# A change to a kernel

A Trainium2 kernel in raw Bass. Each change is traced through the code before it is run; then its result is given, and at the end why.

## The inputs

From the reference program:

~~~python
D_MODEL = 1024
BATCH = 1
SEQ = 256
DEPTH = 1
D_MIX = D_MODEL
D_CONF = D_MIX // 4
D_ATT = D_MIX // 4
D_SC = D_MIX // 4
D_POOL = D_MIX - D_CONF - D_ATT - D_SC
HEAD_DIM = 64
N_ATT_HEADS = D_ATT // HEAD_DIM
CONF_KERNEL = 31
SC_KERNEL = 3
POOL_WINDOWS = (2, 4, 8, 16)
N_POOL_GROUPS = len(POOL_WINDOWS)
POOL_GROUP_DIM = D_POOL // N_POOL_GROUPS
D_FF = 4 * D_MODEL
D_PLE = 256
Q_BLOCK = 128
EPS = 1e-6
SPLITS = (2 * D_CONF, D_ATT, D_ATT, D_ATT, N_ATT_HEADS, D_SC, D_SC, D_SC, D_POOL)
D_IN = sum(SPLITS)
SPLIT_IDX = tuple(int(s) for s in np.cumsum(SPLITS)[:-1])
DEPTH_2 = 2
N_EVEN = (DEPTH_2 + 1) // 2
N_ODD = DEPTH_2 // 2
ROPE_THETA = 10000.0
MLA_HEADS = 8
MLA_Q_LORA = 384
MLA_KV_LORA = 256
MLA_NOPE = 64
MLA_ROPE = 32
MLA_V = 64
DIFF_HEADS = 4
DIFF_HD = 64
DIFF_V = 2 * DIFF_HD
A_IN = MLA_Q_LORA + MLA_KV_LORA + MLA_ROPE + 2 * DIFF_HEADS * 2 * DIFF_HD + DIFF_HEADS * DIFF_V
A_MIX = MLA_HEADS * MLA_V + DIFF_HEADS * DIFF_V
SSM_HEADS = 8
def setup_inputs(seed=0):
    out = dict(first_inputs(seed))
    for name, value in second_inputs(seed + 1).items():
        if name != "x":
            out[name + "_2"] = value
    return out
def setup_inputs(seed=0):
    import zlib
    import numpy as np
    out = dict(_drawn_inputs(seed))
    spreads = {}
    factors = {'b_forget': 8.0,
     'conf_ln_g': 2.872,
     'conf_ln_b': 7.677,
     'pool_scale': 2.773,
     'g_ple_pre': 5.235,
     'a_q_norm_2': 8.0,
     'a_kv_norm_2': 8.0,
     'a_lq1_2': 5.757,
     'a_lk1_2': 200.0,
     'a_subln_2': 9.11,
     's_conv_b_2': 6.762,
     's_d_2': 200.0,
     's_norm_2': 39.65,
     'h_g_norm_2': 72.714,
     'h_lower_bound_2': 8.0,
     'norm_ffn_2': 5.936,
     'a_lq2_2': 5.433,
     'a_lk2_2': 4.901,
     's_dt_bias_2': 8.0,
     's_a_log_2': 8.0}
    for name, (base, spread) in spreads.items():
        noise = np.random.default_rng([zlib.crc32(name.encode()), seed]).standard_normal(out[name].shape)
        drawn = base * np.exp(spread * noise) if base else spread * noise
        out[name] = jnp.asarray(drawn.astype(out[name].dtype))
    for name, factor in factors.items():
        out[name] = (out[name] * factor).astype(out[name].dtype)
    return out
~~~

## The kernel

This version passes the check below. Parts that the changes do not touch are left out, as marked.

~~~python
from contextlib import ExitStack
import numpy as np
import concourse.bass as bass
from concourse import mybir
ALU = mybir.AluOpType
ACT = mybir.ActivationFunctionType
F32 = mybir.dt.float32
F32R = mybir.dt.float32r
BF16 = mybir.dt.bfloat16
I32 = mybir.dt.int32
AX = mybir.AxisListType.X
EPS = 1e-6
# ... lines 13 to 16 left out
SCN = 11136
LEVELS = [64, 32, 16, 8, 4, 2, 1]
# ... lines 19 to 26 stand in the diff
_at = 0
for _n, _c in P_COLS:
# ... lines 29 to 31 left out
STEPS = {
    "act_first": ("act_hs act_first_high act_forget_probs act_pool_out act_short_tap act_masks act_sigmoid act_q act_k act_v act_pool_v act_short_h act_pool_diff act_forget_exp "
# ... lines 34 to 40 stand in the diff
                  "dve_forget_inverse dve_short_in dve_short_tap dve_short_out "
# ... lines 42 to 48 stand in the diff
    "dve_gates": "dve_embed dve_p_low dve_softplus dve_tap dve_sum",
    "pe_first": ("pe_forget pe_band pe_forget_logits pe_forget_turned pe_forget_mixed pe_conf_mean pe_conf_variance "
# ... lines 51 to 58 left out
    def up(self, name, *step):
        s, by = STEPS_OF.get(name, name), 16 if name.startswith("dma") else 1
        n = self.now.get(s, 0) + by
        self.now[s] = n
        assert self.value.setdefault((name, step), n) == n, (name, step)
        return self.semaphore(s), by
    def at(self, name, *step):
        return self.semaphore(STEPS_OF.get(name, name)), self.value[name, step] if self.filled else 1
# ... lines 67 to 74 left out
HALF = (slice(0, 512), slice(512, 1024))
def tokens(tb):
    return slice(128 * tb, 128 * tb + 128)
def program(nc, D, out):
    with ExitStack() as ctx:
        def sb(name, shape, dt=F32):
            return ctx.enter_context(nc.sbuf_tensor(name, shape, dt))
# ... lines 82 to 87 left out
        up, at = tally.up, tally.at
        ps = [ctx.enter_context(nc.psum_tensor(f"ps{i}", [128, 512], F32)) for i in range(8)]
        cst = sb("cst", [128, C_N])
# ... lines 91 to 96 stand in the diff
        xh, xl = (xhl[:, :, i, :] for i in range(2))
        hs = sb("hs", [128, 2, 1024])
        hsf = hs[:, :, :].rearrange("p a b -> p (a b)")
        junk = sb("junk", [128, 1024])
        raw = [sb(f"raw{i}", [128, 2048]) for i in range(NRAW)]
        wh, wl = (sb(n, [128, NW, 2048], F32R) for n in ("wh", "wl"))
        at_f = nc.sbuf_base
        fh = sb("fh", [128, 3, 512], F32R)
        fl = sb("fl", [128, 3, 512], F32R)
        fh_f, fl_f = (nc.alloc_sbuf_tensor_at(f"fs{i}", [128, 1536], F32, offset=at_f + 6144 * i) for i in range(2))
        f6, l6 = (y[:, :, :].rearrange("p a (k n) -> p (a k) n", k=2) for y in (fh, fl))
# ... lines 108 to 113 stand in the diff
        phl = [nc.alloc_sbuf_tensor_at(f"ph{i}", [128, 2, 256], F32R, offset=at_s + 4 * (2560 + 512 * i)) for i in range(2)]
        def P(name, i=0, n=1):
            return prm[:, P_AT[name] + i:P_AT[name] + i + n]
# ... lines 117 to 131 left out
        sc = Scratch()
        wf = sc(8, 36)
        band = sc(4, 2, 256)
# ... lines 135 to 162 left out
        sc = Scratch()
# ... lines 164 to 179 left out
        sc = Scratch()
# ... lines 181 to 191 left out
        ST2 = fh_f[:, 0:512].rearrange("p (a b) -> p a b", a=4)
        hm = fh_f[:, 512:1536].rearrange("p (a b) -> p a b", a=8)
# ... lines 194 to 200 stand in the diff
        Eb = xff[:, 512:1280].rearrange("p (a b) -> p a b", a=2)
        Mb = xff[:, 1280:2048].rearrange("p (a b) -> p a b", a=2)
# ... lines 203 to 205 left out
        def slot(src, kt, n):
            slots.append((src, kt, n))
# ... lines 208 to 216 left out
        S = {}
# ... lines 218 to 259 left out
            return i % NW == NW - 1
# ... lines 261 to 267 stand in the diff
               6: ((5, 2), (7, 1)), 7: ((7, 6), (0, 2))}
        TURN = {0: ((0, 1), (2, 3)), 1: ((4, 5), (6, 0)), 2: ((7, 2), (4, 5)), 3: ((6, 0), (6, 0)), 4: ((1, 0), (4, 2)),
                5: ((6, 5), (6, 5)), 6: ((6, 0), (5, 2))}
        LAST = {1: S["out"][0], 2: DOWN["ff"][15], 3: S["gate"][3], 4: S["aout"][1], 5: DOWN["f0"][10], 6: S["sout"][3],
# ... lines 272 to 293 left out
        def tensor(e):
            def mm(o, a, b, start, stop):
                return e.matmul(o, a, b, start=start, stop=stop, skip_group_check=True)
# ... lines 297 to 318 left out
            def feat_parts(i, banks):
# ... lines 320 to 322 left out
                for t in range(2):
                    c = slice(128 * t, 128 * t + 128)
# ... lines 325 to 327 left out
                        e.wait_ge(*halves_ready(i))
                    for k in range(kt):
                        d = mm(ps[banks[t]][:, 0:256], wL[:, k, c], xh[:, k, :], False, k == kt - 1)
                d.then_inc(*up("pe_slot", i))
            def tok(i, outs, tb, k0=0, first=True, final=True, x=(xh, xl), x_low=None):
                wH, wL = weight(i)
                kt, s = slots[i][1], tokens(tb)
                if tb == 0:
                    e.wait_ge(*at("act_high", i))
                for o, c in outs:
                    for k in range(kt):
                        mm(o, x[0][:, k0 + k, s], wH[:, k, c], first and k == 0, False)
                if x_low:
                    e.wait_ge(*x_low)
                for o, c in outs:
                    for k in range(kt):
                        mm(o, x[1][:, k0 + k, s], wH[:, k, c], False, False)
                if tb == 0:
                    e.wait_ge(*halves_ready(i))
                for o, c in outs:
                    for k in range(kt):
                        d = mm(o, x[0][:, k0 + k, s], wL[:, k, c], False, final and k == kt - 1)
                if tb == 1:
                    d.then_inc(*up("pe_slot", i))
                return d
            def tok_pair(i, bank, tb, early=False, x_low=None, between=(None, None)):
# ... lines 354 to 372 left out
                if x_low:
                    e.wait_ge(*x_low)
# ... lines 375 to 381 left out
                for k in range(8 - tb):
                    d = mm(both, xh[:, k, s], wL[:, k, :, :], False, k == 7)
                if tb == 1:
                    for j in (i, i + 1):
                        d = mm(o[:, place(i, j)], xh[:, 7, s], weight(j)[1][:, 7, :], False, True)
                        d.then_inc(*up("pe_slot", j))
                return d
            def sums(n, tb):
# ... lines 390 to 396 stand in the diff
                    d.then_inc(*up("pe_turned", n, tb, c))
            def project(n, sl, i, tb, order, x_low=None):
                tok(sl[i], sums(n, tb), tb, 2 * i, i == order[0], False, x_low=x_low)
            def project_half(n, sl, i, tb, half, x_low=None):
                s, c, o = tokens(tb), HALF[half], ps[ACC[n][tb][half]][:, :]
                wH, wL = weight(sl[i])
                if (tb, half) == (0, 0):
                    e.wait_ge(*at("act_high", sl[i]))
                for k in range(2):
                    mm(o, xh[:, 2 * i + k, s], wH[:, k, c], False, False)
                if x_low:
                    e.wait_ge(*x_low)
                for k in range(2):
                    mm(o, xl[:, 2 * i + k, s], wH[:, k, c], False, False)
                if (tb, half) == (0, 0):
                    e.wait_ge(*halves_ready(sl[i]))
                for k in range(2):
                    d = mm(o, xh[:, 2 * i + k, s], wL[:, k, c], False, k == 1)
                d.then_inc(*(up("pe_slot", sl[i]) if (tb, half) == (1, 1) else up("pe_sums", n, tb, half)))
            def project_end(n, sl, tb, half, order, x_low=None):
                s, c, o = tokens(tb), HALF[half], ps[ACC[n][tb][half]][:, :]
                for i in order[2:]:
                    wH, wL = weight(sl[i])
                    if (tb, half) == (0, 0):
                        e.wait_ge(*at("act_high", sl[i]))
                    for x in (xh, xl):
                        if x is xl and i == order[2] and x_low:
                            e.wait_ge(*x_low)
                        for k in range(2):
                            mm(o, x[:, 2 * i + k, s], wH[:, k, c], False, False)
                    if (tb, half) == (0, 0):
                        e.wait_ge(*halves_ready(sl[i]))
# ... lines 429 to 446 left out
            def first_mixer():
# ... lines 448 to 544 left out
                sl, order = S["out"], (3, 2, 1, 0)
# ... lines 546 to 581 left out
            def ffn(l):
# ... lines 583 to 687 left out
            def gate():
                bank, order = ((4, 5), (6, 0)), (0, 1, 2, 3)
                e.wait_ge(*at("dve_p_low"))
                d = tok(S["proj"], [(ps[bank[0][c]][:, :], HALF[c]) for c in range(2)], 0, x=phl)
                d.then_inc(*up("pe_proj"))
                norm_turn(2, 0)
                tok(S["proj"], [(ps[bank[1][c]][:, :], HALF[c]) for c in range(2)], 1, x=phl)
                e.wait_ge(*at("act_xh", 2, 0, 1))
                for i in order[:3]:
                    project(3, S["gate"], i, 0, order, at("dve_xl", 2, 0, 1) if i == order[0] else None)
                e.wait_ge(*at("act_embed", 0, 1))
                norm_turn(2, 1)
                for half in range(2):
                    project_half(3, S["gate"], 3, 0, half)
                e.wait_ge(*at("act_xh", 2, 1, 1))
                for i in order[:3]:
                    project(3, S["gate"], i, 1, order, at("dve_xl", 2, 1, 1) if i == order[0] else None)
                project_half(3, S["gate"], 3, 1, 0)
# ... lines 706 to 708 left out
            def wide(n, names, banks):
                todo = [(name, i) for name in names for i in range(2)]
                e.wait_ge(*at("act_xh", n, 0, 1))
                for tb in range(2):
                    for name, i in todo:
# ... lines 714 to 717 left out
                        d = tok(S[name][i], [(ps[banks[name][tb]][:, :], slice(0, 512))], tb, 4 * i, i == 0, i == 1,
                                x_low=at("dve_xl", n, tb, 1) if (name, i) == todo[0] else None)
                        if tb == 0 and i == 1:
                            d.then_inc(*up("pe_wide", name))
                    if tb == 0:
                        e.wait_ge(*at("act_xh", n, 1, 1))
            def attention():
# ... lines 725 to 874 left out
                sl, order = S["aout"], (2, 3, 0, 1)
# ... lines 876 to 890 left out
                for i in (2, 3):
                    project(4, sl, i, 1, order)
                norm_turn(4, 0)
                e.wait_ge(*at("dve_mix2_low", 1, 1))
                project(4, sl, 0, 1, order)
                for half in range(2):
# ... lines 897 to 906 stand in the diff
                    feat(S["hf"][i], ps[3 + i])
                for i in range(4):
                    if i == 1:
                        e.wait_ge(*at("dve_dt_cumulated"))
                        for tb in range(2):
                            d = turn(ps[0][:, 128 * tb:128 * tb + 128], T2[:, tokens(tb)])
# ... lines 913 to 916 left out
                def score(n, x, y):
                    for tb in range(2):
                        o, c = ps[LEVEL_BANK[n][tb]], tokens(tb)
                        if n == 8:
                            e.wait_ge(*at("act_hq", 1))
# ... lines 922 to 1024 left out
                sl, order = S["sout"], (0, 1, 2, 3)
# ... lines 1026 to 1048 left out
        def scalar(e):
            squares = []
            def square(step, src, acc, scale):
# ... lines 1052 to 1055 left out
                e.activation(junk[:, 512 * i:512 * i + n], src, ACT.Square, scale=scale, accum_out=acc).then_inc(
                    *up("act_square", *step))
            high = [0]
            def highs(upto):
                while high[0] <= min(upto, len(slots) - 1):
# ... lines 1061 to 1063 left out
                        e.wait_ge(*at("pe_slot", i - NW))
                    e.activation(high_of(i), raw_of(i), ACT.Copy).then_inc(*up("act_high", i))
# ... lines 1066 to 1074 stand in the diff
                for c in range(2):
                    if n == 0:
                        e.wait_ge(*at(f"dma_h{tb}"))
                    else:
                        e.wait_ge(*at("dve_h", n, tb, c))
                    square(("norm", n, tb, c), h[:, tb, HALF[c]], st[:, 3 * tb + c:3 * tb + c + 1], 1.0 / 32)
            def post_squares(n, tb):
                for c in range(2):
                    if n < 3:
                        e.wait_ge(*sums_ready(n, tb, c))
                        src = ps[ACC[n][tb][c]][:, :]
                    else:
                        e.wait_ge(*at("dve_embed", tb, c))
                        src = e0[:, tb, HALF[c]]
                    square(("post", n, tb, c), src, st[:, 6 + 3 * tb + c:7 + 3 * tb + c], 1.0 / 32)
            def softplus(who, x, a, u, w, l, between=None):
# ... lines 1091 to 1093 left out
                e.activation(u, a, ACT.Exp, scale=-1.0).then_inc(*up("act_softplus", who, "exp"))
# ... lines 1095 to 1101 left out
                e.activation(w, l, ACT.Exp, scale=-1.0).then_inc(*up("act_softplus", who, "inverse"))
            def tap(k):
# ... lines 1104 to 1107 left out
                e.activation(cacc[:, 1, :] if k == 0 else tap_ring[:, k % 6, :], upad[:, 1, k:k + 256], ACT.Identity,
                             scale=P("dw", TAPS + k)).then_inc(*up("act_tap", k))
# ... lines 1110 to 1253 left out
            def ffn(l):
# ... lines 1255 to 1305 left out
            def gate():
                def embed(tb):
                    e.wait_ge(*(at("pe_slot", S["proj"]) if tb else at("pe_proj")))
                    for c in range(2):
                        e.activation(e0[:, tb, HALF[c]], ps[((4, 5), (6, 0))[tb][c]][:, :], ACT.Copy).then_inc(
                            *up("act_embed", tb, c))
                def sigmoids(tb):
                    for c in range(2):
                        e.wait_ge(*sums_ready(3, tb, c))
                        e.activation(sgm[:, tb, HALF[c]], ps[ACC[3][tb][c]][:, :], ACT.Sigmoid).then_inc(*up("act_gate", tb, c))
# ... lines 1316 to 1332 left out
                sigmoids(1)
# ... lines 1334 to 1341 stand in the diff
                e.wait_ge(*at("pool_zero_q"))
                for j in range(2):
                    for tb in range(2):
                        s, v = tokens(tb), ps[((3, 7), (1, 2))[j][tb]][:, :].rearrange("p (k n) -> p k n", k=4)
                        e.wait_ge(*at("pe_roped", j, tb))
                        if j == 0:
                            for i in range(2):
                                r = slice(64 * i, 64 * i + 64)
                                e.activation(dqm.rearrange("p (k i) n -> p k i n", i=2)[r, :, i, s], v[r], ACT.Copy).then_inc(
                                    *up("act_dq", tb, i))
                        else:
                            e.activation(dkT[:, :, s], v, ACT.Copy).then_inc(*up("act_dk", tb))
# ... lines 1354 to 1357 left out
                for tb in range(2):
                    for c in range(2):
                        e.activation(lat[:, tb, 336 * c:336 * c + 336], ps[((4, 5), (6, 0))[tb][c]][:, 0:336], ACT.Copy).then_inc(
# ... lines 1361 to 1365 left out
                def map_exp(i):
                    c, o = 64 + 6 * (i % 5), ps[LOGIT_BANK[i]]
                    scale = 96.0 ** -0.5 if i >= 8 else 0.125
# ... lines 1369 to 1397 left out
                def map_back(i):
                    for tb in range(2):
                        e.wait_ge(*at("pe_back", i, tb))
                        e.activation(xf[:, 4 + i // 2, tokens(tb)], ps[BACK_BANK[i][tb]][:, 0:128], ACT.Identity,
                                     scale=P("subln")).then_inc(*up("act_back", i, tb))
# ... lines 1403 to 1481 left out
            def recurrent():
                e.wait_ge(*at("dve_bound"))
# ... lines 1484 to 1489 stand in the diff
                def hi_copy(tb):
                    e.wait_ge(*(at("pe_slot", S["hi"][1]) if tb else at("pe_wide", "hi")))
                    e.activation(hiv[:, tb, :], ps[(7, 1)[tb]][:, :], ACT.Copy).then_inc(*up("act_hi", tb))
# ... lines 1493 to 1500 left out
                e.activation(st[R, 61:62], P("alog")[R], ACT.Exp).then_inc(*up("act_rate"))
                softplus("dt", *(dr[R, i, :] for i in range(4)), junk[R, 0:256])
                for i in range(2):
                    v = ps[3 + i][:, :].rearrange("p (t n) -> p t n", t=2)
                    e.wait_ge(*at("pe_slot", S["hf"][i]))
                    e.activation(G[:, 2 * i:2 * i + 2, :], v, ACT.Sigmoid).then_inc(*up("act_forget", i))
                    e.activation(hk[:, 2 * i:2 * i + 2, :], v, ACT.Sigmoid, scale=-1.0).then_inc(*up("act_keys", i))
                    highs(S["hf"][i] + 4)
                e.wait_ge(*at("dve_floor"))
                e.activation(lg, G, ACT.Ln).then_inc(*up("act_log_forget"))
                def conv_silu(i):
                    for t in (2 * i, 2 * i + 1):
                        e.wait_ge(*at("dve_conv", t))
                        e.activation(xb[:, t, :], xb[:, t, :], ACT.Silu, bias=P("cb", t)).then_inc(*up("act_xb", t))
                for i in range(4):
                    e.wait_ge(*at("pe_slot", S["xbc"][i]))
                    e.activation(xf[:, 2 * i:2 * i + 2, :], ps[XBC_BANK[i]][:, :].rearrange("p (t n) -> p t n", t=2),
                                 ACT.Copy).then_inc(*up("act_xbc", i))
# ... lines 1519 to 1599 left out
        def vector(e):
            low = [0]
            def lows(upto):
                while low[0] <= min(upto, len(slots) - 1):
                    i = low[0]
                    e.wait_ge(*at("act_high", i))
                    e.tensor_tensor(low_of(i), raw_of(i), high_of(i).bitcast(F32), ALU.subtract).then_inc(*up("dve_lo", i))
# ... lines 1607 to 1617 left out
            def low_part(t0, t1, tb):
                s = tokens(tb)
                return e.tensor_tensor(xl[:, t0:t1, s], xf[:, t0:t1, s], xh[:, t0:t1, s].bitcast(F32), ALU.subtract)
            def gained(t0, m, tb, bank, gain):
                return e.tensor_tensor(xf[:, t0:t0 + m, tokens(tb)], ps[bank][:, 0:128 * m].rearrange("p (k n) -> p k n", k=m),
                                       gain.unsqueeze(2).to_broadcast([128, m, 128]), ALU.mult)
            def norm_mean(n, tb):
                e.wait_ge(*at("act_square", "norm", n, tb, 1))
                e.tensor_scalar(st[:, 3 * tb + 2:3 * tb + 3], st[:, 3 * tb:3 * tb + 1], st[:, 3 * tb + 1:3 * tb + 2], EPS,
# ... lines 1627 to 1649 stand in the diff
                        e.wait_ge(*at("act_gate", tb, c))
                        e.tensor_tensor(e0[:, tb, HALF[c]], e0[:, tb, HALF[c]], sgm[:, tb, HALF[c]], ALU.mult).then_inc(
# ... lines 1652 to 1660 left out
                for c in range(2):
                    x = e0[:, tb, HALF[c]] if n == 3 else ps[ACC[n][tb][c]][:, :]
                    e.tensor_tensor(hs[:, tb, HALF[c]], x, ROW[n][:, HALF[c]], ALU.mult).then_inc(*up("dve_post", n, tb, c))
                e.wait_ge(*at("pool_rstd", "post", n, tb))
                for c in range(2):
                    e.wait_ge(*at("dve_post", n, tb, c))
                    e.scalar_tensor_tensor(h[:, tb, HALF[c]], hs[:, tb, HALF[c]], r, h[:, tb, HALF[c]], ALU.mult,
                                           ALU.add).then_inc(*up("dve_h", n, tb, c))
            def residual(n, tb):
                for c in range(2):
                    e.wait_ge(*sums_ready(n, tb, c))
                    e.tensor_tensor(h[:, tb, HALF[c]], h[:, tb, HALF[c]], ps[ACC[n][tb][c]][:, :], ALU.add).then_inc(
                        *up("dve_h", n, tb, c))
            def softplus(who, x, a, u, w, l, between=None):
# ... lines 1675 to 1679 left out
                e.tensor_tensor(a, u, a, ALU.subtract).then_inc(*up("dve_softplus", who, "lost"))
# ... lines 1681 to 1690 left out
            def first_mixer():
# ... lines 1692 to 1699 left out
                            e.wait_ge(*at("dve_tap", k - 1))
                            e.scalar_tensor_tensor(o, x, w, o, ALU.mult, ALU.add).then_inc(*up("dve_tap", k))
# ... lines 1702 to 1710 stand in the diff
                    e.wait_ge(*(at("act_high", 0) if t else at("act_first_high")))
                    e.tensor_tensor(z, x, y.bitcast(F32), ALU.subtract).then_inc(*(up("dve_lo", 0) if t else up("dve_first_low")))
# ... lines 1713 to 1724 left out
                e.tensor_scalar(fx, ps[6][R, 0:256], P("bf")[R], -1.0, ALU.add, ALU.mult).then_inc(
# ... lines 1726 to 1789 left out
                        e.scalar_tensor_tensor(scv[:, t, :], cpad[:, t, k:k + 256], P("sc", 3 * t + k), scv[:, t, :], ALU.mult,
                                               ALU.add).then_inc(*up("dve_short_tap", t, k))
# ... lines 1792 to 1822 left out
            def ffn(l):
# ... lines 1824 to 1873 left out
                for j in range(head, n):
# ... lines 1875 to 1893 left out
                    e.tensor_tensor(fl[:, j % 3, :], fb[:, j % 2, :], fh[:, j % 3, :].bitcast(F32), ALU.subtract).then_inc(
                        *up("dve_hidden_low", l, j))
                    if l == "ff" and j == n - 4:
                        e.wait_ge(*at("act_p_high"))
                        e.tensor_tensor(phl[1][:, :, :], pT, phl[0][:, :, :].bitcast(F32), ALU.subtract).then_inc(
                            *up("dve_p_low"))
                lows(down[n - 1] + 1)
            def gate():
# ... lines 1902 to 1914 left out
                norm_scale(3, 0)
                low_half(S["dq"][1], 0)
                norm_low(3, 0)
# ... lines 1918 to 1925 stand in the diff
                def rope(key, dst, src, tb, nh, half, a):
# ... lines 1927 to 1929 left out
                    x1, x2 = src[:, :, 0:half], src[:, :, half:2 * half]
# ... lines 1931 to 2058 left out
                def mix_low(i):
                    t0 = (0, 2, 4, 6)[i]
                    for tb in range(2):
                        e.wait_ge(*at("act_part_high", 4, i, tb))
                        low_part(t0, t0 + 2, tb).then_inc(*up("dve_mix2_low", i, tb))
# ... lines 2064 to 2088 left out
                norm_scale(4, 1)
            def between():
# ... lines 2091 to 2098 stand in the diff
                norm_mean(5, 1)
                lows(S["hi"][1])
                norm_scale(5, 1)
# ... lines 2102 to 2107 stand in the diff
                    *up("dve_softplus", "dt", "x"))
                lows(S["hi"][1] + 4)
                softplus("dt", *(dr[R, i, :] for i in range(4)), junk[R, 0:256])
                e.wait_ge(*at("act_rate"))
                e.wait_ge(*at("dve_softplus", "dt", "y"))
                e.tensor_scalar(dr[R, 1, :], dr[R, 0, :], st[R, 61:62], -1.0, ALU.mult, ALU.mult).then_inc(*up("dve_dt_rate"))
                e.memset(dr[R, 2, :], 1.0).then_inc(*up("dve_dt_ones"))
                e.wait_ge(*at("pool_zero_dt"))
                e.wait_ge(*at("dve_dt_rate"))
                e.wait_ge(*at("dve_dt_ones"))
                e.tensor_tensor_scan(T2[R, :], dr[R, 2, :], dr[R, 1, :], 0.0, ALU.mult, ALU.add).then_inc(*up("dve_dt_sum"))
                e.tensor_copy(T2[32:40, :], dr[R, 0, :]).then_inc(*up("dve_dt_cumulated"))
                e.memset(ones, 1.0).then_inc(*up("dve_ones"))
                e.wait_ge(*at("act_bound", 1))
                for i in range(2):
                    for t in (2 * i, 2 * i + 1):
                        e.wait_ge(*at("act_forget", i))
                        e.tensor_scalar(G[:, t, :], G[:, t, :], st[:, 16 + t:17 + t], st[:, 8 + t:9 + t], ALU.mult,
                                        ALU.add).then_inc(*up("dve_forget_gate", t))
                    if i == 1:
                        e.wait_ge(*at("dve_forget_gate", 3))
                        e.tensor_scalar(G, G, 1e-18, None, ALU.max).then_inc(*up("dve_floor"))
                    for t in (2 * i, 2 * i + 1):
                        e.wait_ge(*at("act_keys", i))
# ... lines 2132 to 2137 left out
                        e.tensor_scalar(xb[:, t, :], xf[:, t, :], P("cw", 4 * t + 3), None, ALU.mult).then_inc(
                            *up("dve_conv_tap", t, 3))
                        for k in (2, 1):
                            e.wait_ge(*at("dve_conv_tap", t, k + 1))
                            e.scalar_tensor_tensor(xb[:, t, 3 - k:256], xf[:, t, 0:253 + k], P("cw", 4 * t + k),
                                                   xb[:, t, 3 - k:256], ALU.mult, ALU.add).then_inc(*up("dve_conv_tap", t, k))
                        e.wait_ge(*at("dve_conv_tap", t, 1))
                        e.scalar_tensor_tensor(xb[:, t, 3:256], xf[:, t, 0:253], P("cw", 4 * t), xb[:, t, 3:256], ALU.mult,
                                               ALU.add).then_inc(*up("dve_conv", t))
# ... lines 2147 to 2149 left out
                    e.tensor_tensor_scan(G[:, t, :], ones, lg[:, t, :], 0.0, ALU.mult, ALU.add).then_inc(*up("dve_decay_sum", t))
# ... lines 2151 to 2311 left out
            for tb in range(2):
# ... lines 2313 to 2321 left out
                e.wait_ge(*at("pool_rstd", "norm", 7, tb))
                e.wait_ge(*at("dve_final", tb, 0))
                e.tensor_scalar(hs[:, tb, HALF[0]], hs[:, tb, HALF[0]], r, None, ALU.mult).then_inc(*up("dve_out", tb))
        def gpsimd(e):
            def rstd(x, *step):
                e.wait_ge(*at("dve_mean", *step))
                e.tensor_tensor(x, x, P("mhalf", 0, x.shape[1]), ALU.pow).then_inc(*up("pool_rstd", *step))
# ... lines 2329 to 2337 left out
            e.dma_start(cst[:, 128:C_N], D["cst"][:, 128:C_N]).then_inc(*up("dma_cst"))
# ... lines 2339 to 2343 left out
            e.dma_start(band, D["band"]).then_inc(*up("dma_band"))
            e.dma_start(wpw, D["w_conf_pw"].rearrange("(k p) n -> p k n", p=128)).then_inc(*up("dma_pw"))
            for g in range(4):
                r = slice(64 * (g % 2), 64 * (g % 2) + 64)
                e.dma_start(wpb[r, g // 2, r], D["w_pool"][g]).then_inc(*up("dma_wp", g))
# ... lines 2349 to 2354 stand in the diff
                    e.wait_ge(*at("pool_tap", k - 1))
                e.tensor_tensor(cacc[:, 1, :], cacc[:, 1, :], tap_ring[:, k % 6, :], ALU.add).then_inc(*up("pool_tap", k))
            for tb in range(2):
                post_rstd(1, tb)
# ... lines 2359 to 2371 stand in the diff
                norm_rstd(3, tb)
# ... lines 2373 to 2378 left out
                rstd(st[:, c:c + 2], "diff", i)
# ... lines 2380 to 2385 stand in the diff
            def part(n):
# ... lines 2387 to 2392 left out
                e.tensor_tensor(d3[:, :, m:2 * m], g3[:, :, m:2 * m], ref, ALU.subtract).then_inc(*up("pool_parted", n))
            e.wait_ge(*at("dve_decay_sum", 3))
# ... lines 2395 to 2409 left out
        def sync(e):
            for tb in range(2):
                e.dma_start(h[:, tb, :], D["x"][tokens(tb), :]).then_inc(*up(f"dma_h{tb}"))
            e.dma_start(prm[:, :], D["prm"]).then_inc(*up("dma_prm"))
# ... lines 2414 to 2428 left out
        def _(e):
            sync(e)
        @block.tensor
        def _(e):
            tensor(e)
        @block.scalar
        def _(e):
            scalar(e)
        @block.vector
        def _(e):
            vector(e)
        @block.gpsimd
        def _(e):
            gpsimd(e)
def constants():
# ... lines 2444 to 2453 left out
    for dim, at in ((32, 0), (64, 32)):
        inv = (f(1) / np.power(f(10000.0), np.arange(0, dim, 2, dtype=f) / f(dim))).astype(f)
        ang = (pos[:, None] * inv[None, :]).astype(f)
        for tb in range(2):
# ... lines 2458 to 2462 left out
    band = np.zeros((256, 4, 256), f)
# ... lines 2464 to 2466 left out
    band = np.ascontiguousarray(band.reshape(2, 128, 4, 256).transpose(1, 2, 0, 3))
    hm = np.zeros((128, 8, 128), f)
# ... lines 2469 to 2473 left out
def kernel(**inputs):
    import concourse.bacc as bacc
# ... lines 2476 to 2478 left out
    def put(name, v, j=0):
        v = np.asarray(v)
# ... lines 2481 to 2489 stand in the diff
        put(name, tiles(src))
    for name, src in (("dw", a["w_conf_dw"][0]), ("sc", a["w_sc"][0]), ("cw", a["s_conv_w_2"][0])):
        k, n = src.shape
        put(name, src.reshape(k, n // 128, 128).transpose(2, 1, 0).reshape(128, -1))
# ... lines 2494 to 2500 left out
    prm[:, P_AT["mhalf"]:P_AT["mhalf"] + 4] = -0.5
# ... lines 2502 to 2515 stand in the diff
        D[n] = nc.dram_tensor("in_" + n, v.shape, F32, kind="ExternalInput").ap()
        feed["in_" + n] = v
    out = nc.dram_tensor("out_0", (256, 1024), F32, kind="ExternalOutput").ap()
    program(nc, D, out)
    r = run(nc, [feed], core_ids=[0])
    return r.results[0]["out_0"].reshape(1, 256, 1024)
~~~

## The check

Each version is built for the chip and then run in the instruction-level simulator with its race detector on. The run must end, and the outputs must be finite and agree with the reference within bounds. A version can fail by a data race, a semaphore race, a deadlock, NaN or inf, wrong values, a read of memory that it has not written, or a refusal by the build. The simulator fills memory that was never written with NaN and refuses most reads of bytes that still belong to an earlier tile.

## Change 1, to the kernel above

~~~diff
--- before.py
+++ after.py
@@ -19,8 +19,7 @@
 TAPS = 31
 C_ID, C_MA, C_MT, C_ONE, C_SEL, C_ROPE = 0, 128, 256, 384, 512, 1536
 C_N = C_ROPE + 2 * 96
-P_COLS = [("g_mix_pre", 8), ("g_mlp_pre", 8), ("g_ple_pre", 8), ("nm0", 8), ("nm1", 8), ("nf0", 8), ("nf1", 8),
-          ("dw", 2 * TAPS), ("ln_g", 2), ("ln_b", 2), ("sc", 6), ("pool_scale", 2), ("cw", 32), ("cb", 8),
+P_COLS = [("g_mix_pre", 8), ("dw", 2 * TAPS), ("ln_g", 2), ("ln_b", 2), ("sc", 6), ("pool_scale", 2), ("cw", 32), ("cb", 8),
           ("qn", 3), ("kvn", 2), ("subln", 1), ("s_norm", 4), ("g_norm", 1), ("lb0", 4), ("lb1", 4),
           ("bf", 1), ("dtb", 1), ("alog", 1), ("fsel", 4), ("eps", 1), ("mhalf", 4)]
 P_AT = {}
@@ -34,7 +33,7 @@
                   "act_forget_turned act_forget_out act_conf_std act_conf_silu act_conf_out"),
     "act_attention": ("act_latent act_dq act_dk act_dv act_lambda act_q_latent act_k_latent act_v_latent act_qk_turned "
                       "act_exp act_map_turned act_latent_out act_back"),
-    "act_recurrent": ("act_bound act_hq act_forget act_keys act_log_forget act_rate act_z act_hi act_decay act_between "
+    "act_recurrent": ("act_bound act_dt_high act_hq act_forget act_keys act_log_forget act_rate act_z act_hi act_decay act_between "
                       "act_xbc act_hg act_xb act_xs act_cb act_seg act_gated_square act_silu"),
     "act_gates": "act_embed act_gate act_p_high act_softplus",
     "dve_first": ("dve_first_low dve_glu dve_forget_log dve_forget_ones dve_forget_sum dve_forget_rows dve_forget_bias dve_forget_max "
@@ -42,7 +41,7 @@
                   "dve_conf_centred dve_conf_square dve_conf_rstd dve_conf_normed dve_mix_low"),
     "dve_attention": ("dve_rope_read dve_rope dve_latent dve_lambda dve_row_max dve_map_max dve_map_inverse dve_map_weight "
                       "dve_map dve_map_diff dve_diff_out dve_latent_x dve_latent_low dve_k_rope dve_mix2_low"),
-    "dve_recurrent": ("dve_bound dve_forget_gate dve_keys dve_floor dve_ones dve_decay_sum dve_dt_rate dve_dt_ones "
+    "dve_recurrent": ("dve_bound dve_dt_low dve_forget_gate dve_keys dve_floor dve_ones dve_decay_sum dve_dt_rate dve_dt_ones "
                       "dve_dt_sum dve_dt_cumulated dve_score dve_weighed dve_conv_tap dve_conv dve_dt_turned dve_decayed "
                       "dve_state_skip dve_state_sum dve_state_gated dve_state_out dve_gated_sum dve_gated_normed "
                       "dve_gated_out dve_mix3_x dve_mix3_low"),
@@ -91,6 +90,7 @@
         prm = sb("prm", [128, P_N])
         rows = sb("rows", [128, 2, 1024])
         srow = sb("srow", [128, 264])
+        grow = sb("grow", [128, 2, 1024])
         h = sb("h", [128, 2, 1024])
         xf = sb("xf", [128, 8, 256])
         xhl = sb("xhl", [128, 8, 2, 256], F32R)
@@ -108,6 +108,7 @@
         idb = sb("idb", [128, 128], BF16)
         mab = sb("mab", [128, 128], BF16)
         mtb = sb("mtb", [128, 128], BF16)
+        wdt_h, wdt_l = (sb(n, [128, 184], F32R) for n in ("wdt_h", "wdt_l"))
         st = sb("st", [128, 96])
         at_s = nc.sbuf_base
         SC = sb("SC", [128, SCN])
@@ -194,7 +195,7 @@
         xs = fl_f[:, 0:1024].rearrange("p (a b) -> p a b", a=2)
         T2 = fl_f[:, 1024:1280]
         At = fl_f[:, 1280:1360].rearrange("p (a b) -> p a b", a=2)
-        wdt = fl_f[:, 1360:1424].rearrange("p (a b) -> p a b", a=8)
+        wdt = fl_f[:, 1360:1424]
         ones = QK[:, 0, 0:256]
         dr = QK[:, 1, :].rearrange("p (a b) -> p a b", a=4)
         xff = xf[:, :, :].rearrange("p a b -> p (a b)")
@@ -261,7 +262,7 @@
         def place(i, j):
             k = (j - i) ^ turned_pair(i)
             return slice(256 * k, 256 * k + 256)
-        GAIN = [P(n, 0, 8) for n in ("g_mix_pre", "g_mlp_pre", "g_ple_pre", "nm0", "nf0", "nm1", "nf1")]
+        GAIN_ROW = [None, D["g_mlp_pre"], D["g_ple_pre"], *(D[f"norm_{k}_{l}"] for l in range(2) for k in ("mix", "ffn"))]
         ROW = {1: rows[:, 0, :], 2: rows[:, 1, :], 3: rows[:, 0, :]}
         ROW_READY = {1: ("dma_row0", 0), 2: ("dma_row1", 0), 3: ("dma_row0", 1)}
         ACC = {1: ((6, 0), (7, 2)), 2: ((6, 0), (3, 1)), 3: ((7, 2), (3, 1)), 4: ((4, 2), (7, 3)), 5: ((7, 1), (0, 2)),
@@ -390,7 +391,7 @@
                 return [(ps[ACC[n][tb][c]][:, :], HALF[c]) for c in range(2)]
             def norm_turn(n, tb):
                 for c in range(2):
-                    e.wait_ge(*(at("act_hs", n, c) if (n, tb) == (0, 1) or (n, tb, c) == (3, 1, 1) else at("dve_hs", n, tb, c)))
+                    e.wait_ge(*(at("act_hs", n, c) if (n, tb) == (0, 1) else at("dve_hs", n, tb, c)))
                     for k in range(4):
                         d = turn(ps[TURN[n][tb][c]][:, 128 * k:128 * k + 128],
                                  hs[:, tb, 512 * c + 128 * k:512 * c + 128 * k + 128])
@@ -897,10 +898,11 @@
                     project_half(4, sl, 1, 1, half)
             def recurrent():
                 wide(5, ("z", "hi"), {"z": (3, 4), "hi": (7, 1)})
-                e.wait_ge(*at("dma_wdt"))
-                e.wait_ge(*at("dve_h", 5, 1, 1))
-                for k in range(8):
-                    d = mm(ps[0][0:8, 0:256], wdt[:, k, :], xf[:, k, :], k == 0, k == 7)
+                for n, (w, x) in enumerate(((wdt_h, xh), (wdt_h, xl), (wdt_l, xh))):
+                    if n != 1:
+                        e.wait_ge(*(at("dve_dt_low") if n else at("act_dt_high")))
+                    for k in range(8):
+                        d = mm(ps[0][:, 0:256], w[:, 8 * k:8 * k + 128], x[:, k, :], n == 0 and k == 0, n == 2 and k == 7)
                 d.then_inc(*up("pe_dt"))
                 for i in range(2):
                     e.wait_ge(*at("act_z", i))
@@ -1066,9 +1068,13 @@
                     high[0] += 1
             def norm_high(n, tb):
                 for c in range(2):
-                    e.wait_ge(*at("dve_xf", n, tb, c))
-                    e.activation(xh[:, 4 * c:4 * c + 4, tokens(tb)], xf[:, 4 * c:4 * c + 4, tokens(tb)], ACT.Copy).then_inc(
-                        *up("act_xh", n, tb, c))
+                    if n == 0:
+                        e.wait_ge(*at("dve_xf", n, tb, c))
+                        x = xf[:, 4 * c:4 * c + 4, tokens(tb)]
+                    else:
+                        e.wait_ge(*at("pe_turned", n, tb, c))
+                        x = ps[TURN[n][tb][c]][:, :].rearrange("p (k n) -> p k n", k=4)
+                    e.activation(xh[:, 4 * c:4 * c + 4, tokens(tb)], x, ACT.Copy).then_inc(*up("act_xh", n, tb, c))
             def part_high(t0, t1, tb, step):
                 e.activation(xh[:, t0:t1, tokens(tb)], xf[:, t0:t1, tokens(tb)], ACT.Copy).then_inc(*up("act_part_high", *step))
             def norm_squares(n, tb):
@@ -1334,8 +1340,6 @@
                 post_squares(3, 1)
                 highs(S["dk"][1])
                 norm_squares(3, 1)
-                e.wait_ge(*at("pool_rstd", "norm", 3, 1))
-                e.activation(hs[:, 1, HALF[1]], h[:, 1, HALF[1]], ACT.Identity, scale=st[:, 5:6]).then_inc(*up("act_hs", 3, 1))
             def attention():
                 norm_high(3, 1)
                 highs(S["lat"][3] + 1)
@@ -1484,6 +1488,9 @@
                 e.activation(st[:, 8:12], st[:, 12:16], ACT.Sigmoid).then_inc(*up("act_bound", 0))
                 e.activation(st[:, 16:20], st[:, 12:16], ACT.Sigmoid, scale=-1.0).then_inc(*up("act_bound", 1))
                 norm_high(5, 1)
+                e.wait_ge(*at("dma_wdt"))
+                e.wait_ge(*at("pool_zero_dt_pad"))
+                e.activation(wdt_h[:, 0:64], wdt, ACT.Copy).then_inc(*up("act_dt_high"))
                 def z_silu(tb):
                     e.wait_ge(*(at("pe_slot", S["z"][1]) if tb else at("pe_wide", "z")))
                     e.activation(sz[:, tb, :], ps[(3, 4)[tb]][:, :], ACT.Silu).then_inc(*up("act_z", tb))
@@ -1627,23 +1634,28 @@
                                 ALU.add, ALU.add).then_inc(*up("dve_mean", "norm", n, tb))
             def norm_scale(n, tb):
                 e.wait_ge(*at("pool_rstd", "norm", n, tb))
+                if n and tb == 0:
+                    e.wait_ge(*at(f"dma_grow{n % 2}", n))
                 for c in range(2):
-                    e.tensor_scalar(hs[:, tb, HALF[c]], h[:, tb, HALF[c]], st[:, 3 * tb + 2:3 * tb + 3], None,
-                                    ALU.mult).then_inc(*up("dve_hs", n, tb, c))
+                    if n == 0:
+                        d = e.tensor_scalar(hs[:, tb, HALF[c]], h[:, tb, HALF[c]], st[:, 3 * tb + 2:3 * tb + 3], None, ALU.mult)
+                    else:
+                        d = e.scalar_tensor_tensor(hs[:, tb, HALF[c]], h[:, tb, HALF[c]], st[:, 3 * tb + 2:3 * tb + 3],
+                                                   grow[:, n % 2, HALF[c]], ALU.mult, ALU.mult)
+                    d.then_inc(*up("dve_hs", n, tb, c))
             def norm_rows(n, tb):
                 norm_mean(n, tb)
                 norm_scale(n, tb)
-            def norm_columns(n, tb):
+            def norm_columns(tb):
                 for c in range(2):
-                    e.wait_ge(*at("pe_turned", n, tb, c))
-                    gained(4 * c, 4, tb, TURN[n][tb][c], GAIN[n][:, 4 * c:4 * c + 4]).then_inc(*up("dve_xf", n, tb, c))
+                    e.wait_ge(*at("pe_turned", 0, tb, c))
+                    gained(4 * c, 4, tb, TURN[0][tb][c], P("g_mix_pre", 4 * c, 4)).then_inc(*up("dve_xf", 0, tb, c))
             def norm_low(n, tb):
-                norm_columns(n, tb)
-                norm_columns_low(n, tb)
-            def norm_columns_low(n, tb):
                 for c in range(2):
+                    t, s = slice(4 * c, 4 * c + 4), tokens(tb)
+                    x = xf[:, t, s] if n == 0 else ps[TURN[n][tb][c]][:, :].rearrange("p (k n) -> p k n", k=4)
                     e.wait_ge(*at("act_xh", n, tb, c))
-                    low_part(4 * c, 4 * c + 4, tb).then_inc(*up("dve_xl", n, tb, c))
+                    e.tensor_tensor(xl[:, t, s], x, xh[:, t, s].bitcast(F32), ALU.subtract).then_inc(*up("dve_xl", n, tb, c))
             def post_rows(n, tb, between=None):
                 if n == 3:
                     for c in range(2):
@@ -1702,9 +1714,9 @@
                 norm_rows(0, 0)
                 norm_mean(0, 1)
                 for tb in range(2):
-                    norm_columns(0, tb)
-                for tb in range(2):
-                    norm_columns_low(0, tb)
+                    norm_columns(tb)
+                for tb in range(2):
+                    norm_low(0, tb)
                 for t in range(2):
                     x, y, z = (z.rearrange("p (k n) -> p k n", k=8)[:, :, 128 * t:128 * t + 128]
                                for z in (raw_of(0), high_of(0), low_of(0)))
@@ -1918,8 +1930,7 @@
                 post_rows(3, 1, lambda: low_half(S["dq"][1], 1))
                 lows(S["dk"][0])
                 norm_mean(3, 1)
-                e.wait_ge(*at("pool_rstd", "norm", 3, 1))
-                e.tensor_scalar(hs[:, 1, HALF[0]], h[:, 1, HALF[0]], st[:, 5:6], None, ALU.mult).then_inc(*up("dve_hs", 3, 1, 0))
+                norm_scale(3, 1)
                 lows(S["dk"][1])
             def attention():
                 ropes = []
@@ -2091,8 +2102,7 @@
                 e.tensor_tensor(st[:, 12:16], P("lb1", 0, 4), P("lb0", 0, 4), ALU.subtract).then_inc(*up("dve_bound"))
                 residual(5, 0)
                 norm_rows(5, 0)
-                norm_columns(5, 0)
-                norm_columns_low(5, 0)
+                norm_low(5, 0)
                 lows(S["z"][1])
                 residual(5, 1)
                 lows(S["hi"][0])
@@ -2102,6 +2112,8 @@
             def recurrent():
                 norm_low(5, 1)
                 lows(S["hi"][0] + 4)
+                e.wait_ge(*at("act_dt_high"))
+                e.tensor_tensor(wdt_l[:, 0:64], wdt, wdt_h[:, 0:64].bitcast(F32), ALU.subtract).then_inc(*up("dve_dt_low"))
                 R = slice(0, 8)
                 e.wait_ge(*at("pe_dt"))
                 e.tensor_scalar(dr[R, 0, :], ps[0][R, 0:256], P("dtb")[R], None, ALU.add).then_inc(
@@ -2349,6 +2361,10 @@
             e.dma_start(rows[:, 0, :], D["g_mix_post"].partition_broadcast(128)).then_inc(*up("dma_row0", 0))
             e.dma_start(rows[:, 1, :], D["g_mlp_post"].partition_broadcast(128)).then_inc(*up("dma_row1", 0))
             e.dma_start(srow[:, :], D["srow"].partition_broadcast(128)).then_inc(*up("dma_srow"))
+            def gain_row(n):
+                e.dma_start(grow[:, n % 2, :], GAIN_ROW[n].partition_broadcast(128)).then_inc(*up(f"dma_grow{n % 2}", n))
+            gain_row(1)
+            gain_row(2)
             for k in range(1, TAPS):
                 e.wait_ge(*at("act_tap", k))
                 if k > 1:
@@ -2359,13 +2375,18 @@
                 norm_rstd(1, tb)
             e.wait_ge(*at("dve_post", 1, 1, 1))
             e.dma_start(rows[:, 0, :], D["g_ple_post"].partition_broadcast(128)).then_inc(*up("dma_row0", 1))
+            e.wait_ge(*at("dve_hs", 1, 1, 1))
+            gain_row(3)
             e.dma_start(pT, D["pT"].rearrange("(k p) n -> p k n", p=128)).then_inc(*up("dma_pT"))
+            e.memset(wdt_h[:, 64:184].bitcast(F32), 0.0)
+            e.memset(wdt_l[:, 64:184].bitcast(F32), 0.0).then_inc(*up("pool_zero_dt_pad"))
             e.wait_ge(*at("dve_hidden_low", "ff", 15))
             e.memset(dqm, 0.0).then_inc(*up("pool_zero_q"))
             for tb in range(2):
                 post_rstd(2, tb)
                 norm_rstd(2, tb)
-            e.wait_ge(*at("dve_post", 2, 1, 1))
+            e.wait_ge(*at("dve_hs", 2, 1, 1))
+            gain_row(4)
             e.dma_start(rows[:, 1, :], D["norm_final_2"].partition_broadcast(128)).then_inc(*up("dma_row1", 1))
             for tb in range(2):
                 post_rstd(3, tb)
@@ -2380,6 +2401,10 @@
             for n in (4, 5):
                 for tb in range(2):
                     norm_rstd(n, tb)
+                if n == 4:
+                    e.wait_ge(*at("dve_hs", 4, 1, 1))
+                    gain_row(5)
+                    gain_row(6)
             e.memset(T2, 0.0).then_inc(*up("pool_zero_dt"))
             e.dma_start(wdt, D["s_w_in_2"][:, 1536:1544].rearrange("(k p) n -> p k n", p=128)).then_inc(*up("dma_wdt"))
             e.dma_start(hm, D["hmask"]).then_inc(*up("dma_hm"))
@@ -2481,9 +2506,7 @@
         prm[0:v.shape[0], P_AT[name] + j:P_AT[name] + j + v.shape[1]] = v
     def tiles(v):
         return v.reshape(-1, 128).T
-    for name, src in (("g_mix_pre", a["g_mix_pre"][0]), ("g_mlp_pre", a["g_mlp_pre"][0]), ("g_ple_pre", a["g_ple_pre"][0]),
-                      ("nm0", a["norm_mix_2"][0]), ("nm1", a["norm_mix_2"][1]), ("nf0", a["norm_ffn_2"][0]),
-                      ("nf1", a["norm_ffn_2"][1]), ("ln_g", a["conf_ln_g"][0]), ("ln_b", a["conf_ln_b"][0]),
+    for name, src in (("g_mix_pre", a["g_mix_pre"][0]), ("ln_g", a["conf_ln_g"][0]), ("ln_b", a["conf_ln_b"][0]),
                       ("pool_scale", a["pool_scale"][0]), ("cb", a["s_conv_b_2"][0]), ("qn", a["a_q_norm_2"][0]),
                       ("kvn", a["a_kv_norm_2"][0]), ("subln", a["a_subln_2"][0]), ("s_norm", a["s_norm_2"][0]),
                       ("g_norm", a["h_g_norm_2"][0]), ("lb0", a["h_lower_bound_2"][0]), ("lb1", a["h_lower_bound_2"][1])):
@@ -2502,14 +2525,14 @@
     srow = np.concatenate([a["s_d_2"][0], a["a_lq1_2"][0], a["a_lk1_2"][0], a["a_lq2_2"][0], a["a_lk2_2"][0]])
     cst, band, hm = constants()
     arrays = {"x": a["x"][0], "pT": np.ascontiguousarray(a["p"][0, 0].T), "prm": prm, "srow": srow, "cst": cst,
-              "band": band, "hmask": hm, "w_pool": a["w_pool"][0], "norm_final_2": a["norm_final_2"]}
+              "g_mlp_pre": a["g_mlp_pre"][0], "g_ple_pre": a["g_ple_pre"][0], "band": band, "hmask": hm, "w_pool": a["w_pool"][0], "norm_final_2": a["norm_final_2"]}
     for n in ("w_in", "w_conf_pw", "w_out", "w_up", "w_down", "w_ple_gate", "w_ple_proj", "g_mix_post", "g_mlp_post",
               "g_ple_post", "a_w_in_2", "a_w_uq_2", "a_w_ukv_2", "a_w_out_2", "s_w_in_2", "s_w_out_2"):
         arrays[n] = a[n][0]
-    for n in ("ffn_gate", "ffn_up", "ffn_down"):
+    for n in ("ffn_gate", "ffn_up", "ffn_down", "norm_mix", "norm_ffn"):
         for l in range(2):
             arrays[f"{n}_{l}"] = a[n + "_2"][l]
-    nc = bacc.Bacc("TRN2", target_bir_lowering=False, num_devices=1)
+    nc = bacc.Bacc("TRN2", target_bir_lowering=False, num_devices=1, dynamic_dma_scratch_size=8192)
     D, feed = {}, {}
     for n, v in arrays.items():
         v = np.ascontiguousarray(v)
~~~

### Trace

1. The hunks in order.
- `P_COLS`: seven 8-column gains become one; `prm` loses 56 columns.
- `STEPS`: adds `act_dt_high`, `dve_dt_low`.
- Buffers: `grow` [128, 2, 1024] F32; `wdt_h`, `wdt_l` [128, 184] F32R; `wdt` becomes a 2-D view.
- `GAIN` becomes `GAIN_ROW`, a list of DRAM rows.
- `norm_turn`: the `act_hs` case for (3, 1, 1) goes.
- PE `recurrent`: the dt product uses split weights and writes 128 rows of `ps[0]`.
- ACT `norm_high`: for n > 0 it reads the TURN bank, after `pe_turned`. The ACT share of `hs` for norm 3 goes. `act_dt_high` is added.
- DVE: `norm_scale` applies the gain; `norm_columns` serves only norm 0; `norm_low` for n > 0 reads the TURN bank. Norm 3 tb 1 goes fully to DVE. `dve_dt_low` is added.
- Pool: `gain_row(1..6)` on `dma_grow0/1`, two pad memsets, moved waits.
- Host: new arrays, and `dynamic_dma_scratch_size=8192`.

2. Space. The printed `sb` calls can be added per partition, apart from `NRAW` and `NW` (and the left-out lines 82 to 87). `cst` 6912, `rows` 8192, `srow` 1056, `h` 8192, `xf` 8192, `xhl` 16384, `hs` 8192, `junk` 4096, `fh` and `fl` 12288, three bf16 masks 768, `st` 384, `SC` 44544: 119200. `prm` is 209 columns before (836 bytes) and 153 after (612). Before: 120036 + 8192 × (NRAW + 2 NW). The Trainium skill's SBUF page gives 224 KiB active less 16 KiB scratch, about 208 KiB, so NRAW + 2 NW is at most 11. After, with 11: 119812 + 90112 + 8192 (`grow`) + 1472 (`wdt_h`, `wdt_l`) = 219588. With the scratch at 8192 the limit is about 221,000. It fits on the printed allocations. The `prm` cut is 224 = 7 × 32 bytes and each `wdt` tile is 23 × 32, so the raw offsets `at_f` and `at_s` keep their residue modulo 32.

3. Gain rows. Indices 3..6 come out as norm_mix_0, norm_ffn_0, norm_mix_1, norm_ffn_1, the old order nm0, nf0, nm1, nf1. Does a row get overwritten while still read? Rows 1 and 2 go to `grow` slots 1 and 0 at the start. Row 3 (slot 1, `dma_grow1` to 32) follows `dve_hs` 1,1,1. Row 4 (slot 0, to 32) follows `dve_hs` 2,1,1. Rows 5 and 6 (to 48 each) follow `dve_hs` 4,1,1, which comes after both norm 3 and norm 4. One transfer is in flight per semaphore, since each is waited for by `norm_scale(n, 0)` before the wait that allows the next. The cycle test: `dve_hs` n,1,1 needs `pool_rstd` norm n,1, which Pool issues before it waits. No cycle.

4. `rows[:, 1, :]` is now reloaded after `dve_hs` 2,1,1 in place of `dve_post` 2,1,1. The later step depends on `h`, hence on `dve_post`, through `dve_h`, `act_square`, `dve_mean` and `pool_rstd`. The replacement is stronger.

5. The dt product. `w[:, 8 * k:8 * k + 128]` at k = 0 is columns 0..127, at k = 3 24..151, at k = 7 56..183: inside 184. Output rows 0..7 take columns 8k..8k+7, the right weights; the other rows are unused. Columns 64..183 are zeroed by Pool. `pool_zero_dt_pad` sits on the second memset and is waited for by ACT before `act_dt_high`, on which PE and DVE wait. Whether the first memset is covered by the second's increment rests on Pool order per core; both run over the same 128 partitions, and a core does its share of one before the next. The memset goes through `.bitcast(F32)` into an F32R operand, and the DMA into 2-D `wdt` keeps a source of [128, 8, 8] (64 elements on each side). Whether the builder objects to either is not shown by any printed line.

6. TURN banks. Formerly DVE copied the bank to `xf` (`dve_xf`), ACT made `xh` from `xf`, and DVE made `xl` from `xf`. So `act_xh` n,tb,1 implied that the bank was free. Now the last reader is `norm_low`:
`x = xf[:, t, s] if n == 0 else ps[TURN[n][tb][c]]...`, after `e.wait_ge(*at("act_xh", n, tb, c))`.
The bank is free only at `dve_xl`. Question: does PE reuse a TURN bank after waiting only for `act_xh`?

7. Norm 5: TURN is (6, 5) for both tb; `wide` writes (3, 4) and (7, 1). `norm_turn(5, 1)` waits for `dve_hs` 5,1, which DVE issues after `norm_low(5, 0)`. ACT's read is before that `norm_low`. Closed. Norm 3: TURN is (6, 0) twice; `norm_low(3, 0)` precedes `norm_scale(3, 1)` on DVE, and the new `norm_turn` waits for that scale in both halves. Closed.

8. Norm 2 in the gate. TURN[2][0] = (7, 2) and ACC[3][0] = (7, 2), the same two banks. The PE lines:
`norm_turn(2, 0)` writes 7 and 2; the projection for tb 1 writes 6 and 0; then
`e.wait_ge(*at("act_xh", 2, 0, 1))` and
`project(3, S["gate"], i, 0, order, at("dve_xl", 2, 0, 1) if i == order[0] else None)`.
With i = 0 this calls `tok(sl[0], [(ps[7], ..), (ps[2], ..)], 0, 0, True, False, x_low=...)`. In `tok` the first loop, `mm(o, x[0][:, k0 + k, s], wH[:, k, c], first and k == 0, False)`, runs before `if x_low: e.wait_ge(*x_low)`. That is four matmuls: two into bank 7, the first with start, then two into bank 2.

9. Does another wait order these with DVE's read? The one in front is `at("act_high", i)`, an ACT weight copy whose printed waits include `pe_slot`; it has no need of `dve_xl` 2,0. The `halves_ready` wait comes after the first loop. The body of `weight` is left out, but the explicit `x_low` wait sits later in `tok`.
DVE's `norm_low(2, 0)` with c = 1 waits for `act_xh` 2,0,1, the same increment that releases PE, then reads `ps[2]` over 512 columns and all partitions. The c = 0 read of `ps[7]` precedes it on DVE but is likewise not awaited by PE. So the reads of banks 7 and 2 are unordered with PE's writes to them. The Trainium skill's PSUM page says a TensorE write and a VectorE access to one bank × quadrant at once raise a collision and the reader mostly gets wrong data.

10. Was this safe before? Yes: DVE read `xf` there, and the bank was finished at `dve_xf` 2,0,1, which preceded `act_xh` 2,0,1. For tb 1, TURN[2][1] = (4, 5) while ACC[3][1] = (3, 1), so that half does not clash.

11. Weighing. The missing order in the gate follows from printed lines on every schedule: `act_xh` releases both the DVE read and the PE overwrite of banks 7 and 2, and the `dve_xl` wait comes four matmuls too late. The builder questions of step 5 come first if they bite, but nothing printed shows that they do. The gain rows, the space and the waits close. The forecast is a data race on PSUM between `norm_low(2, 0)` and the first gate projection.

Verdict before the run: it fails with a data race (chance of passing: 5 in 100).

### Result

The version failed with a data race.

~~~text
PsumBankConflict: PSUM bank conflict (core 0): PE WRITE(ps7) and the earlier DVE READ(ps7) both use PSUM bank 7, partitions 0-31, and nothing orders them: the earlier instruction is DVE instruction #230 and engine PE is only synchronized with DVE instructions through #227.
Prior Instruction I-7897 : DVE TensorTensor wait:S[act_xh]>=9 out=[dt.float32r@xhl_set+256:[[4096, 128], [512, 4], [1, 128]]] in=[dt.float32@ps7_set:[[512, 128], [1, 512]], dt.float32@xhl_set:[[4096, 128], [512, 4], [1, 128]]] op=AluOpType.subtract  update:S[dve_xl]++1
Current Instruction I-2089 :  PE Matmult wait:S[act_high]>=47 out=[dt.float32@ps7_set:[[512, 128], [1, 512]]] in=[dt.float32r@wh_set+4096:[[8192, 128], [1, 512]], dt.float32r@xhl_set:[[4096, 128], [1, 128]]] start_tensor_calc=True stop_tensor_calc=False tile_size=(128, 128) tile_position=(0, 0) 
~~~

## Trying a fix

Steps 8 and 9 found it: I-7897 is `norm_low(2, 0)` at c = 0 (`act_xh` 9), reading `ps7`; I-2089 is the first gate matmul. PE needs `dve_xl` 2,0,1 before the first projection, covering banks 7 and 2. No other printed reuse shows it.

~~~diff
--- before.py
+++ after.py
@@ -695,4 +695,5 @@
                 tok(S["proj"], [(ps[bank[1][c]][:, :], HALF[c]) for c in range(2)], 1, x=phl)
                 e.wait_ge(*at("act_xh", 2, 0, 1))
+                e.wait_ge(*at("dve_xl", 2, 0, 1))
                 for i in order[:3]:
                     project(3, S["gate"], i, 0, order, at("dve_xl", 2, 0, 1) if i == order[0] else None)
~~~

The added wait puts both DVE reads before the start matmul into bank 7 and the later one into bank 2. It adds no cycle: PE already awaited this count after four matmuls that signal nothing. No space or semaphore count changes. The main risk is a hidden second conflict in `ffn`, whose bank choices for norms 4 and 6 are left out; norms 3 and 5 look closed on printed lines. Chance of passing: 77 in 100.

The patched version passed the check.

The pass confirms the order in `gate` and shows no second conflict in `ffn`; the patched version was not run on a chip. The try's clearance of the other norms went further than the printed lines: norm 1 also feeds `ffn`, with banks 6 and 0 in both `TURN[1][1]` and `ACC[2][0]`, and `lat` for tb 1 takes norm 3's TURN banks 6 and 0. The PE lines that write those banks there are left out, so only the pass speaks for their order. The patch cures the fault. One count covers both banks, so bank 7 waits for DVE's read of bank 2 as well, slightly more than needed. It gives up the overlap of the first four matmuls with `norm_low(2, 0)`, and leaves the `x_low` wait there redundant. No part of the change goes.

## Why change 1 failed

The rule that decides the case is that a PSUM bank may be overwritten only after its last reader has finished, and the change moved that reader: for n > 0 a TURN bank is free at `dve_xl`, no longer at `act_xh`. Before it, `dve_xf` came ahead of `act_xh` and marked the bank's last read, so the one wait on `act_xh` was enough.

A chip is exposed too: the Trainium skill's PSUM page states that a TensorE write and a VectorE read on one bank and quadrant at once raise `PSUM_COLLISION`, and the reader mostly gets wrong data (not run).

The trace in hindsight. The forecast of a data race was right. Steps 8 and 9 decided it. The message confirms bank 7; bank 2 is not named but has the same gap. Steps 1 and 2 miscount `prm` before the change: the old `P_COLS` adds up to 201 columns (804 bytes), not 209 (836), and seven 8-column gains become one, so `prm` loses 48 columns (192 = 6 × 32 bytes), not 56 (224). The sum before is then 120004 in place of 120036; the bound of 11 and the residue modulo 32 stand. Recounted: 153 columns after, 119200 bytes, 219588 against about 221,000, and the slice 56..183 within 184 all hold.

The build ran through, so the result settles step 5's doubts on the memset bitcast and the `wdt` DMA shape, and shows that the allocations of step 2 fit. The space total rested on left-out lines 82 to 87, step 9 on the left-out body of `weight`, and the "Closed" of step 7 for norm 3 on the left-out PE lines that write `lat`. The patched version passed with the gain rows, the dt product and the other TURN banks as the change left them.

To carry over. When a change makes a later instruction the last reader of a PSUM bank, look up every next writer of that bank in the tables and the code, and check that a wait orders it after the new reader, directly or through a later step as in step 7. That wait must stand before the writer's first matmul into the bank rather than part-way through.
